# A change to a kernel

A Trainium2 kernel in raw Bass. Each change is traced through the code before it is run; then its result is given, and at the end why.

## The inputs

From the reference program:

~~~python
D_MODEL = 1024
BATCH = 1
SEQ = 512
DEPTH = 2
N_MEM = 256
NORM_EPS = 1e-6
ROPE_THETA = 500000.0
HEAD_DIM = 64
ROT_DIM = HEAD_DIM // 4
BLOCK = 128
LRU_WIDTH = D_MODEL
LRU_HEADS = 4
LRU_HEAD_DIM = LRU_WIDTH // LRU_HEADS
CONV_WIDTH = 4
LRU_C = 8.0
B_HEADS = 8
B_WIDTH = B_HEADS * HEAD_DIM
DILATED_PATTERN = ((128, 1), (512, 4), (2048, 16))
C_HEADS = 16
C_KV_HEADS = 2
C_WINDOW = 128
C_Q_WIDTH = C_HEADS * HEAD_DIM
C_KV_WIDTH = C_KV_HEADS * HEAD_DIM
C_QKV = C_Q_WIDTH + 2 * C_KV_WIDTH
XA_HEADS = 4
XA_HEAD_DIM = 128
XA_WIDTH = XA_HEADS * XA_HEAD_DIM
D_FF = -(-8 * D_MODEL // (3 * 256)) * 256
AB_IN = 2 * LRU_WIDTH + 3 * B_WIDTH
AB_SPLITS = (LRU_WIDTH, 2 * LRU_WIDTH, 2 * LRU_WIDTH + B_WIDTH, 2 * LRU_WIDTH + 2 * B_WIDTH)
AB_OUT = LRU_WIDTH + B_WIDTH
N_EVEN = (DEPTH + 1) // 2
N_ODD = DEPTH // 2
NEG = -1e30
kernel_name = "hybrid_rglru_dilated_swa_sink_block"
~~~

The reference program's inputs, by name, type and shape:

~~~text
x: float32 [1, 512, 1024]
mem: float32 [1, 256, 1024]
mix_norm: float32 [2, 1024]
ab_w_in: float32 [1, 1024, 3584]
lru_conv_w: float32 [1, 4, 1024]
lru_conv_b: float32 [1, 1024]
lru_wa: float32 [1, 4, 256, 256]
lru_ba: float32 [1, 4, 256]
lru_wx: float32 [1, 4, 256, 256]
lru_bx: float32 [1, 4, 256]
lru_lambda: float32 [1, 1024]
ab_w_out: float32 [1, 1536, 1024]
c_w_qkv: float32 [1, 1024, 1280]
c_b_qkv: float32 [1, 1280]
c_sinks: float32 [1, 16]
c_w_out: float32 [1, 1024, 1024]
c_b_out: float32 [1, 1024]
xa_norm: float32 [2, 1024]
xa_mem_norm: float32 [2, 1024]
xa_wq: float32 [2, 1024, 512]
xa_wkv: float32 [2, 1024, 1024]
xa_wo: float32 [2, 512, 1024]
ffn_norm: float32 [2, 1024]
ffn_w_gate_up: float32 [2, 1024, 5632]
ffn_w_down: float32 [2, 2816, 1024]
final_norm: float32 [1024]
~~~

## The kernel

This version passes the check below. Parts that the changes do not touch are left out, as marked.

~~~python
import concourse.bass as bass
from concourse import mybir
from contextlib import ExitStack
F32 = mybir.dt.float32
F32R = mybir.dt.float32r
ALU = mybir.AluOpType
ACT = mybir.ActivationFunctionType
AX = mybir.AxisListType
P = 128
T = 512
D = 1024
DB = D // P
# ... lines 13 to 18 left out
HD = 64
# ... lines 20 to 26 left out
SLOTS = 4
CHUNK = (12, 10)
# ... lines 29 to 65 left out
ROT = HD // 4
# ... lines 67 to 121 left out
def trunk(nc, x, mem, w_in, w_gates, w_out0, w_qkv, w_out1, xa_wq, xa_wkv, xa_wo, w_gate_up, w_down,
          vectors, gains, mask0, mask1, rope_cos, rope_sin, identity, out):
    ctx = ExitStack()
    with ctx:
# ... lines 126 to 144 left out
        w_hi = at("w_hi", [P, SLOTS, 2, 512], F32R, z_wh)
        w_lo = at("w_lo", [P, SLOTS, 2, 512], F32R, z_raw)
# ... lines 147 to 188 left out
        quad_v = at("quad_v", [P, 2, 4, 4, P], F32, z_x)
        quad_v_lo = at("quad_v_lo", [P, 2, 4, 4, P], F32R, z_x)
        copied = {n: at(f"copied_{n}", [P, QHALF], F32, z_mv + 1024 * i) for i, n in enumerate(("c1", "c5", "u2", "u3"))}
        gain = at("gain", [P, D], F32, z_y + 8192)
        row_sq = at("row_sq", [P, 2 * TB, BANK], F32, z_zh)
        y_out = at("y_out", [P, TB, D], F32, z_zl)
        sq = at("sq", [P, 2, T], F32, z_const)
        acc = at("acc", [P, T], F32, z_const + 4096)
        rstd = at("rstd", [P, T], F32, z_const + 6144)
        ident = at("ident", [P, P], F32, z_const + 8192)
        ones_r = at("ones_r", [P, P], F32R, z_const + 8704)
        ones = ones_r[:].bitcast(F32)
        vec = at("vec", [P, NCOL], F32, z_const + 9216)
        z_small = z_const + 9216 + (4 * NCOL + 31) // 32 * 32
        small = at("small", [P, 8 * 8], F32, z_small)
        neg_sinks = at("neg_sinks", [P, C_HEADS], F32, z_small + 32)
        root = at("root", [P, 1], F32, z_small + 4640)
        stat = at("stat", [P, 3, 6, TB], F32, z_small + 256)
        cos_t = at("cos_t", [P, T], F32, z_small + 544)
        sin_t = at("sin_t", [P, T], F32, z_small + 2592)
        rms_tok = at("rms_tok", [P, 2 * TB], F32, z_small + 4672)
        stat0 = at("stat0", [P, 3, 5, 2 * TB], F32, z_small + 4704)
        mem_rstd = at("mem_rstd", [P, M], F32, z_small + 5184)
        rms_q = at("rms_q", [P, 2 * TB], F32, z_small + 6208)
        acc_hi, acc_lo = at("acc_hi", [P, T], F32R, z_const + 6144), at("acc_lo", [P, T], F32R, z_const + 4096)
        assert z_small + 6240 <= nc.sbuf_usable_end, (z_small + 6240, nc.sbuf_usable_end)
        ps = ctx.enter_context(nc.psum_tensor("ps", [P, 8, BANK], F32))
        flat = ps[:, :, :].rearrange("p b n -> p (b n)")
        def bank(group, m):
            return (group % 2) * 4 + m
        def quad_block(q, i, j, lo=False):
            return (quad_raw_lo if lo else quad_raw)[:, 2 * (q % 2) + i - 1, :, P * (j - 1):P * j]
        def kind_full(q, i):
            if i in (1, 2):
                return quad_block(q, i, 1)
            if i == 3:
                return quad_block(q, 2, 2)
            return quad_v[:, q % 2, {5: 0, 6: 1, 7: 2, 4: 3}[i]]
        def kind_lo(q, i):
            if i in (1, 2):
                return quad_block(q, i, 1, True)
            if i == 3:
                return quad_block(q, 2, 2, True)
            return quad_v_lo[:, q % 2, {5: 0, 6: 1, 7: 2, 4: 3}[i]]
        def kind_hi(i):
            return quad_hi[:, KIND_SLOT[i]]
        def runs():
            return [(l, c) for l in (0, 1) for c in (0, 1)]
        AFTER_RUN = {UNIT0[f"down{l}{c}"] + j: (QUAD0[l, c] + QUADS[c], j) for l, c in runs() for j in range(SLOTS)}
        def last_unit_done(eng, l, c):
            if c == 0:
                eng.wait_ge(s_ff, 4 * PLAIN * (l + 1))
            else:
                eng.wait_ge(s_done, TOLD[f"down{l}0"] + DB)
        def slot_left(eng, l, c, slot):
            if slot < SLOTS - 1:
                eng.wait_ge(s_used, UNIT0[f"down{l}{c}"] if slot == 2 else UNIT0[f"down{l}{c}"] - SLOTS + slot + 2)
            else:
                last_unit_done(eng, l, c)
        def sem(name):
            return ctx.enter_context(nc.semaphore(name))
        def v(name, m=0, n=1):
            return vec[:, COL[name] + m:COL[name] + m + n]
        s_ident, s_vec, s_rope, s_mask = [sem(n) for n in ("s_ident", "s_vec", "s_rope", "s_mask")]
        s_x = [sem(f"s_x_quarter{i}") for i in range(QUARTERS)]
        s_x1 = sem("s_x_second_tile")
        s_mem = sem("s_mem")
        s_raw = [sem(f"s_raw{i}") for i in range(SLOTS)]
        s_raw_first = [sem("s_first_raw_left"), sem("s_first_raw_right")]
        s_hi_first = sem("s_first_high_half")
        s_begun = sem("s_weight_begun")
        s_hi = sem("s_weight_hi")
        s_lo = sem("s_weight_lo")
        s_lo_first = sem("s_weight_lo_first_half")
        s_used = sem("s_weight_used")
        s_free = [sem("s_banks_free0"), sem("s_banks_free1")]
        s_done = sem("s_projected_tiles")
# ... lines 266 to 271 stand in the diff
        s_v, s_wh, s_wl = sem("s_weight_sums"), sem("s_quad_weight_hi"), sem("s_quad_weight_lo")
        s_p, s_cp, s_c = sem("s_products"), sem("s_copied"), sem("s_quarters")
        s_q_silu, s_q_prod, s_q_hi = sem("s_quad_silu"), sem("s_quad_prod"), sem("s_quad_f_hi")
        s_h = sem("s_h")
        s_sq = sem("s_sq")
        s_acc = sem("s_acc")
        s_ach, s_acl = sem("s_acc_hi"), sem("s_acc_lo")
        s_zh = sem("s_z_hi")
        s_zl = sem("s_z_lo")
        s_sum = sem("s_sum")
        s_rms = sem("s_rms")
        s_diag = sem("s_token_rstd_diagonal")
        s_tok_sum, s_tok_rms, s_tok = sem("s_token_sum"), sem("s_token_rms"), sem("s_token_rstd")
        s_qk = sem("s_qk_scaled")
        s_rstd = sem("s_rstd")
        s_dve, s_act = sem("s_dve_chain"), sem("s_act_chain")
        s_const = sem("s_const")
        s_xp, s_c0, s_xc = sem("s_x_scaled"), sem("s_conv_first"), sem("s_conv")
        s_xch, s_xcl = sem("s_conv_hi"), sem("s_conv_lo")
        s_y_done, s_y, s_yg = sem("s_y_done"), sem("s_y_scaled"), sem("s_gelu")
        s_sp_e, s_sp = sem("s_exp_lambda"), sem("s_softplus")
        s_gate, s_gx = sem("s_gate_i"), sem("s_gated_input")
        s_at, s_lq, s_ls = sem("s_decay"), sem("s_one_minus_a2"), sem("s_input_scale")
        s_rec, s_rech, s_recl = sem("s_rec"), sem("s_rec_hi"), sem("s_rec_lo")
        s_v0 = sem("s_v0")
        s_qkv1, s_qkv1b, s_q1_done = sem("s_qkv1"), sem("s_qkv1_biased"), sem("s_q1_done")
        s_pack, s_spread = [sem(f"s_pack{i}") for i in range(3)], [sem(f"s_spread{i}") for i in range(3)]
        s_rot = sem("s_packs_rotated")
        s_v1p, s_v1 = sem("s_v1_turned"), sem("s_v1")
        s_ms = sem("s_mem_rms")
        s_mh, s_ml = sem("s_mem_hi"), sem("s_mem_lo")
        s_xh, s_xl = sem("s_cross_hi"), sem("s_cross_lo")
        s_pth = sem("s_prob_turned_hi")
        s_rows, s_fin_o = [sem("s_rows_left"), sem("s_rows_right")], [sem("s_final_left"), sem("s_final_right")]
        s_gained, s_mean = sem("s_left_gained"), sem("s_left_mean")
        s_out = sem("s_out")
        ATTN = {}
        xattn_sems = {"s_" + s: sem(f"s_xattn_{s}")
                      for s in ("scores", "max", "read", "exp", "rden", "prob", "turned", "pt", "head", "o_hi", "o_lo", "filler")}
        for name in ("xattn0", "xattn1"):
            a = dict(name=name, heads=XH, before=XH * int(name[-1]), **xattn_plan(), **xattn_sems)
            a["bank"] = lambda i, g=GROUP0[name]: (i + 4 * (g % 2)) % 8
            a["o_banks"] = [a["bank"](i) for i in (6, 7)]
            a["prob"] = [at(f"prob_{name}{i}", [P, a["width"]], F32, z_zh + 4 * a["width"] * i) for i in range(3)]
            z_turned = z_zh + 12 * a["width"]
            homes = [z_turned, z_turned + 8 * a["t_width"], z_x]
            a["prob_th"] = [at(f"prob_th_{name}{i}", [P, a["t_width"]], F32R, o) for i, o in enumerate(homes)]
            a["prob_tl"] = [at(f"prob_tl_{name}{i}", [P, a["t_width"]], F32R, o + 4 * a["t_width"]) for i, o in enumerate(homes)]
            assert z_turned + 16 * a["t_width"] <= z_raw
            ATTN[name] = a
        mx = dict(name="mixer", before=0, **mixer_plan())
        mx_bank = lambda i, g=GROUP0["mixer"]: (i + 4 * (g % 2)) % 8
        mx["s_banks"], mx["k_banks"] = [mx_bank(0), mx_bank(1)], [mx_bank(2), mx_bank(3)]
        mx["t_banks"], mx["o_banks"] = [mx_bank(4), mx_bank(5)], [mx_bank(6), mx_bank(7)]
        wide = 4 * mx["width"]
        early = [z_fh, z_fh + wide, z_fh + 2 * wide, z_fl]
        mx["prob"] = [at(f"prob_mixer{n}", [P, mx["width"]], F32, o)
                      for n, o in enumerate(early + early[:2] + [z_zh + 4 * wide, z_zh + 5 * wide])]
        early = [z_fl + wide, z_fl + 2 * wide]
        mx["prob_t"] = [at(f"prob_t_mixer{n}", [P, mx["width"]], F32, o)
                        for n, o in enumerate(early + early + [z_zh + wide * i for i in range(4)])]
        assert 3 * wide <= 4 * DB * T and z_zh + 6 * wide <= z_raw
        for s in ("scores", "max", "exp", "rden", "prob", "turned", "pt_dve", "pt_act", "head", "o_hi", "o_lo",
                  "filler", "filled"):
            mx["s_" + s] = sem(f"s_mixer_{s}")
        def wait_copied(eng, n, c):
            if c == 0:
                eng.wait_ge(mx["s_pt_dve"], n + 1)
            else:
                eng.wait_ge(mx["s_pt_act"], 2 * n + c)
        def turns_of(s):
            if 4 <= s < STEPS + 4:
                return [((s - 4) // 3, *divmod(k, 3)) for k in (2 * ((s - 4) % 3), 2 * ((s - 4) % 3) + 1)]
            return []
        def output_of(s):
            return (s - 7) // 3 if 7 <= s < STEPS + 7 and s % 3 == 1 else None
        wn = dict(name="window", before=0, **window_plan())
# ... lines 349 to 368 left out
        def loop(eng, count, body):
            if count == 1:
                body(0)
            elif count > 1:
                with eng.Fori(0, count) as i:
                    body(i)
        def free_needed(group):
            return 4 * (group // 2)
        block = ctx.enter_context(nc.Block())
        @block.sync
        def _(sp):
# ... lines 380 to 383 left out
            def unit(u, parts):
# ... lines 385 to 389 left out
                elif u_static >= SLOTS:
                    sp.wait_ge(s_used, u - SLOTS + 2)
                for lo, hi, src in parts:
                    sp.dma_start(raw[:, u_static % SLOTS, :, lo:hi], src).then_inc(s_raw[u_static % SLOTS], 32 // len(parts))
            def rows(w, r0, col, n=512):
                return w[r0:r0 + 2 * P, bass.ds(col, n)].rearrange("(a p) n -> p a n", p=P)
            def stream(name, w, units, col0=0, first=0, count=None, order=None):
                n = GROUPS[name] if count is None else count
                u0 = UNIT0[name] + first * units
                def body(i):
                    keep = seen[0]
                    for j in range(units):
                        unit(u0 + units * i + j, [(0, 512, rows(w, 2 * P * (order[j] if order else j), (first + i) * 512 + col0))])
                    seen[0] = keep + units
                if units % SLOTS == 0:
                    loop(sp, n, body)
                    seen[0] = u0 + n * units
# ... lines 407 to 409 left out
            def ff(l, c):
# ... lines 411 to 419 left out
                for n in range(QUADS[c]):
                    q = QUAD0[l, c] + n
                    col = f0 + 256 * (n // 2 + (0 if c else PLAIN)) + D_FF * (n % 2)
                    for half in range(2):
# ... lines 424 to 426 left out
                        elif half == 0:
# ... lines 428 to 434 left out
            def keys_rest():
                sp.wait_ge(s_qkv1b, 5)
                for e, r in enumerate((slice(0, HD - ROT), slice(HD + ROT, P))):
                    for half, to in enumerate((slice(0, HD - ROT), slice(HD + ROT, P))):
                        sp.dma_start(k1[to, e, :], k1_in[r, :]).then_inc(s_spread[0], 16)
            def keys_turned():
                sp.wait_ge(s_rot, 3)
                row = 32 * PACKS[0].index(DB)
                for e in range(2):
                    for to in (slice(HD - ROT, HD), slice(HD, HD + ROT)):
# ... lines 445 to 465 left out
            for i in range(Y_UNITS):
                if i == 0:
                    for t in range(4):
                        sp.wait_ge(s_qk, 4 + t + 1)
                        sp.dma_start(pack0[1][32 * t:32 * t + 32, :], k0[HD - ROT:HD + ROT, t, :]).then_inc(s_pack[1], 16)
                if i == 2:
                    sp.wait_ge(s_rot, 2)
                    for t in range(4):
                        sp.dma_start(k0[HD - ROT:HD + ROT, t, :], pack0[1][32 * t:32 * t + 32, :]).then_inc(s_spread[1], 16)
# ... lines 475 to 509 left out
            for t in range(TB):
                for half in range(2):
                    c = slice(half * BANK, (half + 1) * BANK)
                    if (t, half) == (TB - 1, 0):
                        continue
# ... lines 515 to 518 left out
        def _(pool):
            def normalise(a, n):
                pool.wait_ge(a["s_rden"], a["before"] + n + 1)
# ... lines 522 to 544 left out
            def high_part(u, slot, u_static=None):
                if u_static in AFTER_RUN:
                    quads, j = AFTER_RUN[u_static]
                    pool.wait_ge(s_p, DONE[quads - 1, (5, 2, 3, 4)[j]])
                pool.wait_ge(s_raw[slot], (u - slot + SLOTS) * (32 // SLOTS))
                pool.sem_inc(s_begun, 1)
                pool.tensor_scalar(w_hi[:, slot], raw[:, slot], 1.0, 1.0, ALU.mult, ALU.mult).then_inc(s_hi, 1)
            def high(u0, u1):
                while u0 < u1 and (u0 % SLOTS or u0 in AFTER_RUN):
                    high_part(u0, u0 % SLOTS, u0)
                    u0 += 1
                def body(i):
                    for j in range(SLOTS):
                        high_part(i * SLOTS + (u0 + j), j)
                loop(pool, (u1 - u0) // SLOTS, body)
                for u in range(u0 + (u1 - u0) // SLOTS * SLOTS, u1):
                    high_part(u, u % SLOTS)
            first = UNIT0["mixer"]
            for side in range(2):
                c = slice(256 * side, 256 * side + 256)
                pool.wait_ge(s_raw_first[side], 16)
                pool.sem_inc(s_begun, 1)
                pool.tensor_scalar(w_hi[:, 0, 0, c], raw[:, 0, 0, c], 1.0, 1.0, ALU.mult, ALU.mult).then_inc(s_hi_first, 1)
            pool.wait_ge(s_hi, FIRST_UNITS)
            high(FIRST_UNITS, first + 2)
            for s in range(STEPS + 2):
                if s % 3 == 0 and s:
                    normalise_pair(s // 3 - 1, first + s + 2)
                else:
                    high(first + s + 2, first + s + 3)
            at_unit = first + STEPS + 4
            for name in ("xattn0", "xattn1"):
                if name == "xattn1":
                    first = UNIT0["window"]
                    high(at_unit, first + 5)
                    normalise_window(0, 0)
                    high(first + 5, first + 6)
                    normalise_window(0, 1)
                    normalise_window(1, 0)
                    high(first + 6, first + 7)
                    normalise_window(1, 1)
                    high(first + 7, first + 8)
                    normalise_window(2, 0)
                    normalise_window(2, 1)
                    normalise_window(3, 0)
                    high(first + 8, first + 9)
                    normalise_window(3, 1)
                    normalise_window(4, 0)
                    normalise_window(4, 1)
                    normalise_window(5, 0)
                    normalise_window(5, 1)
                    high(first + 9, first + 10)
                    normalise_window(6, 0)
                    normalise_window(6, 1)
                    normalise_window(7, 0)
                    normalise_window(7, 1)
                    at_unit = first + 10
                first = UNIT0[name]
                high(at_unit, first + 4)
                for n in range(XH - 1):
                    normalise(ATTN[name], n)
                high(first + 4, first + 5)
                normalise(ATTN[name], XH - 1)
                high(first + 5, first + 8)
                at_unit = first + 8
                l = int(name[-1])
                for c in range(2):
                    high(at_unit, UNIT0[f"down{l}{c}"])
                    at_unit = UNIT0[f"down{l}{c}"]
            high(at_unit, UNITS)
        @block.tensor
        def _(pe):
            def product(o, half, kk, c0, c1, rhi, rlo, start, stop, unit_starts):
                whi, wlo = w_hi[:, half, kk, c0:c1], w_lo[:, half, kk, c0:c1]
                ins = pe.matmul(o, whi, rhi, start=start, stop=False)
                if unit_starts:
# ... lines 621 to 628 stand in the diff
                        (m, kk) for m in range(4) for kk in range(2)]
                    if j == 0:
                        if g_static >= 2:
# ... lines 632 to 637 stand in the diff
                            before(k)
                        if hook and (j, x_) == (hook_at or (min(2, units - 1), 4)):
                            hook()
                        if (j, x_) in hooks:
                            hooks[j, x_]()
                        hi, lo = rhs(k)
                        ins = product(ps[:, bank(g_static, m), 0:n], half, kk, P * m, P * (m + 1), hi, lo,
                                      k == 0, k == 2 * units - 1, x_ == 0 and not (attention_told and j == 0))
                        if j == units - 1 and kk == 1:
                            ins.then_inc(done, 1)
            def opening():
                for k in range(DB):
                    j, kk = divmod(k, 2)
                    zh, zl = z_hi[:, k, :], z_lo[:, k, :]
                    if k == DB - 1:
                        token_sums()
                    if k == 0:
                        pe.wait_ge(s_hi_first, 1)
                    else:
                        pe.wait_ge(s_hi, j + 1)
                    pe.wait_ge(s_zh, k + 1)
                    for m in range(4):
                        if k == 0 and m == 2:
                            pe.wait_ge(s_hi_first, 2)
                        ins = pe.matmul(ps[:, m, :], w_hi[:, j, kk, P * m:P * (m + 1)], zh, start=k == 0, stop=False)
                        if m == 0 and kk == 0:
                            ins.then_inc(s_used, 1)
                    if k == 0:
                        pe.wait_ge(s_lo_first, 1)
                    else:
                        pe.wait_ge(s_lo, j + 1)
                    for m in range(4):
                        pe.matmul(ps[:, m, :], w_lo[:, j, kk, P * m:P * (m + 1)], zh, start=False, stop=False)
                    pe.wait_ge(s_zl, k + 1)
                    for m in range(4):
                        ins = pe.matmul(ps[:, m, :], w_hi[:, j, kk, P * m:P * (m + 1)], zl, start=False, stop=k == DB - 1)
                        if k == DB - 1:
                            ins.then_inc(s_done, 1)
            def stage(name, units, rhs, done, ready=None, norm=None, first=0):
                g0, u0, ng = GROUP0[name], UNIT0[name], GROUPS[name]
                hook = (lambda: (memory_sum if norm == "mem" else norm_sum)(norm, g0 + 1)) if norm else None
                if norm == "mix0":
                    opening()
                    group(g0 + 1, g0 + 1, u0 + units, u0 + units, units, rhs, done, hooks={
                        (0, 1): token_rows, (0, 4): lambda: pe.wait_ge(s_tok_rms, 1),
                        (0, 6): lambda: pe.wait_ge(s_rms, NORM["mix0"] + 1)})
                    return
                group(g0, g0, u0, u0, units, rhs, done, before=ready, hook=hook, first=first, only=ng == 1,
                      hook_at={"mem": (3, 4), "ffn1": (2, 5)}.get(norm))
                if norm == "mem":
                    pe.wait_ge(s_ms, 8)
                elif norm and ng > 1:
                    pe.wait_ge(s_rms, NORM[norm] + 1)
                rest, at_g, at_u = ng - 1, g0 + 1, u0 + units
                def body(i):
                    for s in range(2):
                        group(at_g + s, at_g + s + 2 * i, at_u + units * s, at_u + units * s + 2 * units * i,
                              units, rhs, done)
                if 2 * units % SLOTS == 0:
                    if rest // 2:
# ... lines 698 to 707 stand in the diff
                                       attention_told=told)
            def norm_sum(norm, g):
                if norm in SPLIT:
                    pe.wait_ge(s_acl, SPLIT[norm] + 1)
                else:
                    pe.wait_ge(s_acc, NORM[norm] + 1)
                pe.wait_ge(s_free[g % 2], free_needed(g))
                if norm[:2] == "xa":
                    for t in range(TB):
                        ins = pe.matmul(ps[:, bank(g, 3), t:t + 1], acc[:, t * P:(t + 1) * P], ones[:, 0:1],
                                        start=True, stop=True)
                    ins.then_inc(s_sum, 1)
                    return
                pe.matmul(ps[:, bank(g, 3), :], ones_r[:], acc_hi[:], start=True, stop=False)
                pe.matmul(ps[:, bank(g, 3), :], ones_r[:], acc_lo[:], start=False, stop=True).then_inc(s_sum, 1)
            g_sum = GROUP0["in_x"] + 1
            def token_sums():
                pe.wait_ge(s_acc, NORM["mix0"] + 1)
                for t in range(TB):
                    ins = pe.matmul(ps[:, bank(g_sum, 2), t:t + 1], acc[:, t * P:(t + 1) * P], ones[:, 0:1],
                                    start=True, stop=True)
                ins.then_inc(s_tok_sum, 1)
            def token_rows():
                pe.wait_ge(s_diag, TB)
                pe.matmul(ps[:, bank(g_sum, 3), :], ones[:], acc[:], start=True, stop=True).then_inc(s_sum, 1)
            def memory_sum(norm, g):
                pe.wait_ge(s_ms, 5)
                pe.wait_ge(s_free[g % 2], free_needed(g))
                pe.matmul(ps[:, bank(g, 2), 0:M], ones[:], mem_rstd[:], start=True, stop=True)
                for t in range(MB):
                    ins = pe.matmul(ps[:, bank(g, 3), t:t + 1], mem_rstd[:, t * P:(t + 1) * P], ones[:, 0:1],
                                    start=True, stop=True)
                ins.then_inc(s_ms, 1)
            def z(k):
                return z_hi[:, k, :], z_lo[:, k, :]
            def f(k):
                return f_hi[:, k, :], f_lo[:, k, :]
            def zf(k):
                return zf_hi[:, k, :], zf_lo[:, k, :]
            def quad_product(l, q, i, o, start):
                first_of_layer = q == QUAD0[l, 0]
                if first_of_layer:
                    pe.wait_ge(s_zql, 7 * l + Z_LOWS.index(i) + 1)
                pe.wait_ge(s_wl, LOW[q, i])
                for k in range(4):
                    whi, wlo = kind_hi(i)[:, k, :], kind_lo(q, i)[:, k, :]
                    zh, zl = zq_hi[:, i - 1, k, :], zq_lo[:, Z_SLOT[i], k, :]
                    pe.matmul(o, whi, zh, start=start and k == 0, stop=False, skip_group_check=True)
                    pe.matmul(o, whi, zl, start=False, stop=False, skip_group_check=True)
                    ins = pe.matmul(o, wlo, zh, start=False, stop=k == 3, skip_group_check=True)
                ins.then_inc(s_p, 1)
            def quads(l, c):
                g0, n_quads = GROUP0[f"quads{l}{c}"], QUADS[c]
                def home(n, i):
                    return ps[:, bank(g0 + n, i), 0:QHALF]
                def first_product(n):
                    pe.wait_ge(s_free[(g0 + n) % 2], free_needed(g0 + n))
                    quad_product(l, QUAD0[l, c] + n, 1, home(n, 0), True)
                first_product(0)
                for n in range(n_quads):
                    q = QUAD0[l, c] + n
                    a, b, d = home(n, 0), home(n, 1), home(n, 2)
                    quad_product(l, q, 5, d, True)
                    if n + 1 < n_quads:
                        quad_product(l, q, 2, b, True)
                        pe.wait_ge(s_cp, COPIED[q, "c1"])
                        quad_product(l, q, 6, a, False)
                        pe.wait_ge(s_cp, COPIED[q, "c5"])
                        quad_product(l, q, 3, d, False)
                        pe.wait_ge(s_cp, COPIED[q, "u2"])
                        quad_product(l, q, 7, a, False)
                        first_product(n + 1)
                    else:
                        pe.wait_ge(s_cp, COPIED[q, "c1"])
                        quad_product(l, q, 6, a, False)
                        quad_product(l, q, 2, b, True)
                        pe.wait_ge(s_cp, COPIED[q, "u2"])
# ... lines 785 to 791 left out
            def attention(a, l, fill, next_unit):
                g = GROUP0[a["name"]]
                pe.wait_ge(s_free[g % 2], free_needed(g))
                def scores(n):
# ... lines 796 to 798 left out
                    if n >= 2:
                        pe.wait_ge(a["s_read"], a["before"] + n - 1)
                    b0 = BANK * (a["bank"](0) + 2 * (n % 2))
                    for i, k0_, nk, c in a["scores"]:
# ... lines 803 to 806 left out
                        if n == 0 and i == 0:
                            ins.then_inc(s_used, 1)
# ... lines 809 to 811 left out
                def turns(n):
                    pe.wait_ge(a["s_prob"], a["before"] + n + 1)
                    if n >= 1:
                        pe.wait_ge(a["s_pt"], 2 * (a["before"] + n))
                    t0 = a["bank"](4) * BANK
                    for src, dst in a["turns"]:
                        ins = pe.transpose(flat[:, t0 + dst:t0 + dst + P], a["prob"][n % 3][:, src:src + P], ident[:])
                        if n == 2 and (src, dst) == a["turns"][0]:
                            ins.then_inc(s_used, 1)
                    ins.then_inc(a["s_turned"], 1)
                def values(n):
                    pe.wait_ge(a["s_pt"], 2 * (a["before"] + n + 1))
                    if n >= 2:
                        pe.wait_ge(a["s_o_lo"], a["before"] + n - 1)
                    for j, src, q0_, nq, start in a["values"]:
                        if n == 0:
                            pe.wait_ge(s_xl, 8 * l + 6 + j + 1)
                        o, c = ps[:, a["o_banks"][n % 2], q0_:q0_ + nq], slice(P * n, P * (n + 1))
# ... lines 830 to 852 left out
            def memory_keys(l, units, halves=(0, 1)):
                a, u0 = (mx, UNIT0["mixer"] + Y_UNITS) if l == 0 else (wn, UNIT0["window"] + Q_UNITS)
                for j in units:
# ... lines 856 to 858 left out
                    for m in [2 * e + i for e in halves for i in range(2)]:
                        o = ps[:, a["k_banks"][m // 2], (m % 2) * M:(m % 2 + 1) * M]
                        for kk in range(2):
                            k = 2 * j + kk
                            mh, ml = mem_hi[l][:, k, :], mem_lo[l][:, k, :]
                            whi, wlo = w_hi[:, half, kk, P * m:P * (m + 1)], w_lo[:, half, kk, P * m:P * (m + 1)]
                            ins = pe.matmul(o, whi, mh, start=k == 0 and m % 2 == 0, stop=False, skip_group_check=True)
                            if m == 0 and kk == 0:
                                ins.then_inc(s_used, 1)
# ... lines 868 to 871 left out
            def memory_values(l, j, tiles=range(MB)):
# ... lines 873 to 876 left out
                for t in tiles:
                    o = ps[:, a["o_banks"][t], :]
                    for kk in range(2):
                        k = 2 * j + kk
                        mh, ml = mem_h[:, k, t * P:(t + 1) * P], mem_l[:, k, t * P:(t + 1) * P]
                        ins = pe.matmul(o, mh, w_hi[:, half, kk, :], start=k == 0, stop=False)
                        if j and t == 0 and kk == 0:
                            ins.then_inc(s_used, 1)
                        pe.matmul(o, mh, w_lo[:, half, kk, :], start=False, stop=False)
                        ins = pe.matmul(o, ml, w_hi[:, half, kk, :], start=False, stop=k == DB - 1)
# ... lines 887 to 895 left out
            for hd in range(LRU_HEADS):
                g, u0 = GROUP0["gates"] + hd, UNIT0["gates"] + hd
                group(g, g, u0, u0, 1, lambda k: f(2 * hd + k), s_done,
                      before=lambda k: pe.wait_ge(s_xcl, 2 * hd + k + 1))
            stage("in_k", 4, z, s_done)
            def values_by_token():
                g, u0 = GROUP0["in_v"], UNIT0["in_v"]
                pe.wait_ge(s_free[g % 2], free_needed(g))
                for j in range(4):
                    pe.wait_ge(s_lo, u0 + j + 1)
                    slot = (u0 + j) % SLOTS
                    for t in range(TB):
                        o = ps[:, bank(g, t), :]
                        for kk in range(2):
                            k = 2 * j + kk
                            zh, zl = z_hi[:, k, t * P:(t + 1) * P], z_lo[:, k, t * P:(t + 1) * P]
                            ins = pe.matmul(o, zh, w_hi[:, slot, kk, :], start=k == 0, stop=False)
                            if t == 0 and kk == 0:
                                ins.then_inc(s_used, 1)
                            pe.matmul(o, zh, w_lo[:, slot, kk, :], start=False, stop=False)
                            ins = pe.matmul(o, zl, w_hi[:, slot, kk, :], start=False, stop=k == DB - 1)
# ... lines 917 to 919 left out
            def mixer_scores(s):
# ... lines 921 to 926 left out
                for i in mx["chunks"][c]:
                    c0 = mx["start"][i] - mx["base"][c]
                    for e in range(2):
                        r = slice(HD * e, HD * e + HD)
# ... lines 931 to 935 left out
            def mixer_turns(p, e, c):
# ... lines 937 to 945 left out
                for x_, (i, j, src) in enumerate(mx["blocks"][c]):
                    ins = pe.transpose(ps[:, mx["t_banks"][k % 2], P * x_:P * (x_ + 1)], mx["prob"][n][:, src:src + P],
                                       ident[:])
                ins.then_inc(mx["s_turned"], 1)
            def mixer_values(p):
# ... lines 951 to 955 left out
                for x_, (i, j, src) in enumerate(blocks):
                    for e in range(2):
                        n = 2 * p + e
                        ins = pe.matmul(ps[HD * e:HD * e + HD, mx["o_banks"][p % 2], P * i:P * (i + 1)],
                                        v0[:, j, HD * n:HD * n + HD], mx["prob_t"][n][:, src:src + P], start=x_ == 0,
                                        stop=x_ == len(blocks) - 1)
                ins.then_inc(mx["s_head"], 1)
            def half_columns(a, u0, i, done, s_taken, taken, tiles=(0, 1)):
                u, t, j = u0 + i, i // 2, i % 2
                pe.wait_ge(s_lo, u + 1)
                for m in tiles:
# ... lines 967 to 972 left out
                    if j:
                        ins.then_inc(done, 1)
# ... lines 975 to 983 left out
            out0_unit = ahead(*out0, told=False)
            pe.wait_ge(s_free[GROUP0["mixer"] % 2], free_needed(GROUP0["mixer"]))
            for s in range(STEPS + 5):
# ... lines 987 to 994 left out
                elif s < STEPS:
# ... lines 996 to 1001 left out
            for l in (0, 1):
                if l:
# ... lines 1004 to 1018 left out
                    def window_scores(p, c):
# ... lines 1020 to 1022 left out
                        x_ = 2 * p + c
                        if x_:
                            pe.wait_ge(wn["s_max"], 2 * x_)
                        for i in wn["chunks"][c]:
                            c0 = wn["start"][i] - wn["base"][c]
                            for e in range(2):
                                r = slice(HD * e, HD * e + HD)
# ... lines 1030 to 1034 left out
                    def window_turns(p, e, c):
# ... lines 1036 to 1043 left out
                        for x_, (i, j, src) in enumerate(wn["blocks"][c]):
                            ins = pe.transpose(ps[:, wn["t_banks"][c], P * x_:P * (x_ + 1)], wn["prob"][n][:, src:src + P],
                                               ident[:])
                        ins.then_inc(wn["s_turned"], 1)
                    def window_values(p):
# ... lines 1049 to 1053 left out
                        for x_, (i, j, src) in enumerate(blocks):
                            for e in range(2):
                                n = 2 * p + e
                                ins = pe.matmul(ps[HD * e:HD * e + HD, wn["o_banks"][p % 2], P * i:P * (i + 1)],
                                                v1[:, j, HD * (p // 4):HD * (p // 4) + HD], wn["prob_t"][n][:, src:src + P],
                                                start=x_ == 0, stop=x_ == len(blocks) - 1)
# ... lines 1060 to 1073 left out
                    out1_unit = ahead(*out1, told=False)
# ... lines 1075 to 1154 left out
                xo = (f"xo{l}", 2, f, s_done, lambda k: pe.wait_ge(ax["s_o_lo"], ax["before"] + k + 1))
# ... lines 1156 to 1171 left out
            def rows_of_unit(half, j, t):
# ... lines 1173 to 1175 left out
                for kk in range(2):
                    k = 2 * j + kk
# ... lines 1178 to 1180 left out
                    whi, wlo = w_hi[:, u % SLOTS, kk, :], w_lo[:, u % SLOTS, kk, :]
                    ins = pe.matmul(o, fh, whi, start=False, stop=False, skip_group_check=True)
                    if t == 0 and kk == 0:
                        ins.then_inc(s_used, 1)
# ... lines 1185 to 1200 left out
        def _(dve):
            chain = Chain(dve, s_dve)
            link = chain.link
            told = [0]
            def low_part(u, u_static):
                slot = u_static % SLOTS
                dve.wait_ge(s_hi, u + 1)
                dve.tensor_tensor(w_lo[:, slot], raw[:, slot], w_hi[:, slot].bitcast(F32), ALU.subtract).then_inc(s_lo, 1)
            def low_to(u1):
                for u in range(told[0], min(u1, UNITS)):
                    low_part(u, u)
                told[0] = max(told[0], min(u1, UNITS))
            def first_low(half):
                dve.wait_ge((s_hi_first, s_hi)[half], (2, 1)[half])
                dve.tensor_tensor(w_lo[:, 0, half], raw[:, 0, half], w_hi[:, 0, half].bitcast(F32),
                                  ALU.subtract).then_inc((s_lo_first, s_lo)[half], 1)
            def residual(norm, done, bias=None, group0=0, norm_next=True, units=(), between=None):
                turn = split_turns(*units) if done else {}
                to_hi, to_lo = (zf_hi, zf_lo) if norm[:3] == "ffn" else (z_hi, z_lo)
                def low(m):
# ... lines 1221 to 1225 left out
                    elif m:
# ... lines 1227 to 1237 left out
                if done:
                    low_to(turn[-1])
                for m in range(DB if done else 0):
                    dve.wait_ge(s_done, TOLD[done] + m + 1)
# ... lines 1242 to 1252 left out
                    low_to(min(turn.get(m, 0), UNITS if norm_next else units[1]))
                    if between and m == 3:
                        between()
                if norm_next:
                    for m in range(DB - 1 if done else 0, DB):
                        low(m)
                        if not done:
# ... lines 1260 to 1262 left out
                    if not done:
# ... lines 1264 to 1268 left out
                if done and norm_next:
# ... lines 1270 to 1283 left out
            def rotate(rows, tmp, tiles):
                r = slice(0, 32 * tiles)
# ... lines 1286 to 1323 left out
            def output(a, tile, k):
                dve.wait_ge(a["s_o_hi"], a["before"] + tile + 1)
                dve.tensor_tensor(f_lo[:, k, :], ps[:, a["o_banks"][tile % 2], :], f_hi[:, k, :].bitcast(F32),
                                  ALU.subtract).then_inc(a["s_o_lo"], 1)
            def attention(a, l):
                u0 = UNIT0[a["name"]]
                def maxima(n):
                    st = stat[:, n % 3]
                    dve.wait_ge(a["s_scores"], a["before"] + n + 1)
# ... lines 1333 to 1337 left out
                def denominator(n):
                    st = stat[:, n % 3]
                    dve.wait_ge(a["s_exp"], a["before"] + n + 1)
                    dve.reciprocal(st[:, 4, 0:TB], st[:, 2, 0:TB]).then_inc(a["s_rden"], 1)
                def turned(n):
                    if n >= 3:
                        dve.wait_ge(a["s_head"], a["before"] + n - 2)
                    for half in range(2):
                        dve.wait_ge(s_pth, 2 * XH * l + 2 * n + half + 1)
                        c, t0 = slice(BANK * half, BANK * (half + 1)), (a["bank"](4) + half) * BANK
# ... lines 1348 to 1378 left out
                dve.wait_ge(a["s_o_lo"], a["before"] + XH)
# ... lines 1380 to 1389 left out
            told[0] = 1
# ... lines 1391 to 1429 left out
            def qk_scaled(x_, name):
                for t in range(4):
                    scaled(x_[:, t, :], GROUP0[name], t, TOLD[name] + t + 1)
# ... lines 1433 to 1486 left out
            def mixer_maxima(s):
# ... lines 1488 to 1490 left out
                for e in range(2):
                    dve.wait_ge(mx["s_scores"], 2 * s + e + 1)
                    for i in mx["chunks"][c]:
                        s0, w, c0 = mx["start"][i], P * (i + 1), mx["start"][i] - mx["base"][c]
                        ins = dve.tensor_tensor_reduce(mx["prob"][2 * p + e][:, s0:s0 + w],
                                                       ps[:, mx["s_banks"][e], c0:c0 + w], m0[:, TB * P - w:TB * P],
                                                       -HD ** -0.5, -NEG, ALU.add, ALU.min,
# ... lines 1498 to 1561 left out
            residual("xa0", "out0", group0=GROUP0["out0"], units=(UNIT0["out0"] + 6, UNIT0["xq0"]))
            for l in (0, 1):
                if l:
                    one_over_rms("mix1")
                    wn_unit = UNIT0["window"]
                    def qkv1(dst, group, m, free=1):
                        scaled(dst, GROUP0[group], m, TOLD[group] + m + 1, free)
# ... lines 1569 to 1576 left out
                    def window_maxima(p, c):
# ... lines 1578 to 1580 left out
                        for e in range(2):
                            n = 2 * p + e
                            dve.wait_ge(wn["s_scores"], 2 * (2 * p + c) + e + 1)
                            for i in wn["chunks"][c]:
                                s0, w, c0 = wn["start"][i], wn["wide"][i], wn["start"][i] - wn["base"][c]
                                ins = dve.tensor_tensor_reduce(wn["prob"][n][:, s0:s0 + w],
                                                               ps[:, wn["s_banks"][e], c0:c0 + w], m1[:, 2 * P - w:2 * P],
                                                               -HD ** -0.5, neg_sinks[:, n:n + 1], ALU.add, ALU.min,
# ... lines 1589 to 1688 left out
                    residual("xa1", "out1", bias="b_out", group0=GROUP0["out1"],
                             units=(UNIT0["out1"] + 4, UNIT0["xq1"]))
                one_over_rms(f"xa{l}")
                attention(ATTN[f"xattn{l}"], l)
                residual(f"ffn{l}", f"xo{l}", group0=GROUP0[f"xo{l}"],
                         units=(UNIT0[f"xo{l}"] + 2, UNIT0[f"up{l}0"]))
# ... lines 1695 to 1738 left out
                def weight_sum(q, i):
# ... lines 1740 to 1744 left out
                    elif i == 2:
# ... lines 1746 to 1748 left out
                    elif i == 3:
# ... lines 1750 to 1768 left out
                def quads(c, rest, later):
# ... lines 1770 to 1792 left out
                    for n in range(n_quads):
# ... lines 1794 to 1801 left out
                        if n == 0:
                            rest()
# ... lines 1804 to 1884 left out
                residual("mix1", f"down{l}0", group0=GROUP0[f"down{l}0"], norm_next=False,
                         units=(down0 + CHUNK[0] // 2, down0 + CHUNK[0]), between=lambda: quad_begin(QUAD0[l, 1]))
                quads(1, lambda: None, lambda: None)
                down0 = UNIT0[f"down{l}1"]
                if l == 0:
                    residual("mix1", "down01", group0=GROUP0["down01"], units=(down0 + CHUNK[1] // 2, down0 + CHUNK[1]))
# ... lines 1891 to 1906 left out
        def _(act):
            def weight_high(u):
                act.wait_ge(s_raw[u % SLOTS], 32 * (u // SLOTS + 1))
                if u == 0:
                    act.activation(w_hi[:, 0, 1], raw[:, 0, 1], ACT.Copy).then_inc(s_hi, 1)
                else:
                    act.activation(w_hi[:, u % SLOTS], raw[:, u % SLOTS], ACT.Copy).then_inc(s_hi, 1)
            def residual(norm):
# ... lines 1915 to 1923 left out
                for m in range(DB):
# ... lines 1925 to 1935 left out
                    elif m:
# ... lines 1937 to 1978 left out
            def output(a, tile, k):
                act.wait_ge(a["s_head"], a["before"] + tile + 1)
                act.activation(f_hi[:, k, :], ps[:, a["o_banks"][tile % 2], :], ACT.Copy).then_inc(a["s_o_hi"], 1)
            def attention(a, l):
                def exps(n):
                    st = stat[:, n % 3]
                    act.wait_ge(a["s_max"], a["before"] + n + 1)
                    if n >= 3:
                        act.wait_ge(a["s_turned"], a["before"] + n - 2)
# ... lines 1988 to 1992 left out
                    act.wait_ge(a["s_exp"], a["before"] + n + 1)
                    act.nop().then_inc(a["s_read"], 1)
                def turned(n):
                    act.wait_ge(a["s_turned"], a["before"] + n + 1)
                    if n >= 3:
                        act.wait_ge(a["s_head"], a["before"] + n - 2)
# ... lines 1999 to 2051 left out
            def qk_gathered(i, x_):
                for t in range(4):
                    act.wait_ge(s_qk, 4 * i + t + 1)
                    act.dma_start(pack0[i][32 * t:32 * t + 32, :], x_[HD - ROT:HD + ROT, t, :]).then_inc(s_pack[i], 16)
            def qk_spread(i, x_):
                act.wait_ge(s_rot, i + 1)
                for t in range(4):
                    act.dma_start(x_[HD - ROT:HD + ROT, t, :], pack0[i][32 * t:32 * t + 32, :]).then_inc(s_spread[i], 16)
# ... lines 2060 to 2133 left out
            for l in (0, 1):
                if l:
                    def bias(t, n, x_):
                        act.wait_ge(s_qkv1, n)
                        act.activation(x_, x_, ACT.Identity, bias=v("b_qkv", t)).then_inc(s_qkv1b, 1)
# ... lines 2139 to 2141 left out
                    def gather(t, biased):
# ... lines 2143 to 2145 left out
                        act.dma_start(pack[g % 2][row:row + 32, :], tile[HD - ROT:HD + ROT, :]).then_inc(s_pack[g], 16)
                    def spread(g):
                        act.wait_ge(s_rot, 2 + g + 1)
                        for t in PACKS[g]:
                            row = slot(t)[1]
                            if t < DB:
                                act.dma_start(q1[HD - ROT:HD + ROT, t, :], pack[g % 2][row:row + 32, :]).then_inc(s_spread[g], 16)
# ... lines 2153 to 2269 left out
                def quads(c, rest, later):
# ... lines 2271 to 2290 left out
                    for n in range(n_quads):
# ... lines 2292 to 2302 left out
                        if n == 0:
                            rest()
# ... lines 2305 to 2364 left out
def tables():
# ... lines 2366 to 2378 left out
    rot = HD // 4
# ... lines 2380 to 2383 left out
    root_hd = np.float32(HD ** 0.5)
    return dict(mask0=mask0 * root_hd, mask1=mask1 * root_hd, rope_cos=cos16.astype(np.float32),
                rope_sin=sin16.astype(np.float32), identity=np.eye(P, dtype=np.float32))
def kernel(**inputs):
# ... lines 2388 to 2393 left out
    side = np.concatenate([np.arange(ROT, HD), np.arange(ROT), np.arange(HD, P)])
# ... lines 2395 to 2417 left out
~~~

## The check

Each version is built for the chip and then run in the instruction-level simulator with its race detector on. The run must end, and the outputs must be finite and agree with the reference within bounds. A version can fail by a data race, a semaphore race, a deadlock, NaN or inf, wrong values, a read of memory that it has not written, or a refusal by the build. The simulator fills memory that was never written with NaN and refuses most reads of bytes that still belong to an earlier tile.

## Change 1, to the kernel above

~~~diff
--- before.py
+++ after.py
@@ -266,6 +266,7 @@
         s_ff = sem("s_ff_tiles")
         s_ff_gate, s_ff_silu, s_ff_up = sem("s_ff_gate"), sem("s_ff_silu"), sem("s_ff_up")
         s_ff_prod, s_ff_hi, s_ff_lo = sem("s_ff_prod"), sem("s_ff_hi"), sem("s_ff_lo")
+        s_half = [sem("s_lower_rows"), sem("s_upper_rows")]
         s_zs = sem("s_z_scaled")
         s_zqh, s_zql = sem("s_quad_z_hi"), sem("s_quad_z_lo")
         s_qraw = [sem(f"s_quad_raw{i}") for i in range(SLOTS)]
@@ -621,8 +622,9 @@
                     ins.then_inc(s_used, 1)
                 pe.matmul(o, whi, rlo, start=False, stop=False)
                 return pe.matmul(o, wlo, rhi, start=False, stop=stop)
+            halves_told = [0]
             def group(g_static, g, u0_static, u0, units, rhs, done, n=T, before=None, hook=None, first=0, last=None,
-                      attention_told=False, only=False, hook_at=None, hooks={}):
+                      attention_told=False, only=False, hook_at=None, hooks={}, split=False):
                 for j in range(first, units if last is None else last):
                     rows_first = before and not (only and j == units - 1)
                     order = [(m, kk) for kk in range(2) for m in range(4)] if rows_first else [
@@ -632,6 +634,31 @@
                             pe.wait_ge(s_free[g_static % 2], 4 * (g_static // 2) + (g - g_static) * 2)
                     pe.wait_ge(s_lo, u0 + j + 1)
                     half = (u0_static + j) % SLOTS
+                    if split and not hook and not hooks and not before:
+                        for x_ in range(4):
+                            if j or x_ >= 2:
+                                pe.wait_ge(s_half[0], halves_told[0] - (j < units - 1 or x_ < 3))
+                                pe.wait_ge(s_half[1], halves_told[0] - (j < units - 1 or x_ < 3))
+                            told = j < units - 1 or x_ < 2
+                            halves_told[0] += told
+                            for kk in range(2):
+                                k = 2 * j + kk
+                                hi, lo = rhs(k)
+                                for y_ in range(3):
+                                    for e in range(2):
+                                        m = (x_ + 2 * (1 - e)) % 4
+                                        r = slice(HD * e, HD * e + HD)
+                                        w = (w_lo if y_ == 2 else w_hi)[r, half, kk, P * m:P * (m + 1)]
+                                        ins = pe.matmul(ps[:, bank(g_static, m), 0:n], w, (lo if y_ == 1 else hi)[r],
+                                                        start=k == 0 and y_ == 0 and x_ < 2,
+                                                        stop=k == 2 * units - 1 and y_ == 2 and x_ >= 2)
+                                        if x_ == kk == y_ == e == 0 and not (attention_told and j == 0):
+                                            ins.then_inc(s_used, 1)
+                                        if j == units - 1 and kk == 1 and y_ == 2 and (x_ == 3 or (x_ == 2 and e == 0)):
+                                            ins.then_inc(done, 1 + e)
+                                        elif told and kk == 1 and y_ == 2:
+                                            ins.then_inc(s_half[e], 1)
+                        continue
                     for x_, (m, kk) in enumerate(order):
                         k = 2 * j + kk
                         if before and m == 0:
@@ -698,10 +725,10 @@
                         loop(pe, rest // 2, body)
                     if rest % 2:
                         group(at_g + rest - 1, at_g + rest - 1, at_u + units * (rest - 1),
-                              at_u + units * (rest - 1), units, rhs, done)
+                              at_u + units * (rest - 1), units, rhs, done, split=True)
                 else:
                     for s in range(rest):
-                        group(at_g + s, at_g + s, at_u + units * s, at_u + units * s, units, rhs, done)
+                        group(at_g + s, at_g + s, at_u + units * s, at_u + units * s, units, rhs, done, split=True)
             def ahead(name, units, rhs, done, ready, told=True):
                 g0, u0 = GROUP0[name], UNIT0[name]
                 return lambda j: group(g0, g0, u0, u0, units, rhs, done, before=ready, first=j, last=j + 1,
~~~

### Trace

1. The hunks in order.
- Hunk 1: `s_half = [sem("s_lower_rows"), sem("s_upper_rows")]`, two new semaphores; no memory.
- Hunk 2: `halves_told = [0]`, a build-time counter, and the parameter `split=False` on `group`.
- Hunk 3: a new branch in `group`. It cuts each 128-row product into two 64-row products on partitions 0-63 (e=0) and 64-127 (e=1). It touches `w_hi`, `w_lo`, the rhs, the four banks `bank(g_static, m)`, and `s_used`, `done`, `s_half`.
- Hunk 4: `split=True` on the odd trailing group of `stage` and on its `else` groups.

2. Reach of the branch. The condition is `split and not hook and not hooks and not before`. The two calls with `split=True` pass none of the three, so the branch is taken. Neither call lies inside `loop(pe, rest // 2, body)`, and both have g equal to g_static. The Python counter `halves_told` therefore advances once per emitted step and matches the run-time count. A stage with one group has rest 0 and emits nothing new.

3. Bank schedule from `m = (x_ + 2 * (1 - e)) % 4`:
- x_=0: e=0 to bank 2, e=1 to bank 0.
- x_=1: e=0 to bank 3, e=1 to bank 1.
- x_=2: e=0 to bank 0, e=1 to bank 2.
- x_=3: e=0 to bank 1, e=1 to bank 3.

Every bank gets both halves of K once per unit. Each half carries kk=0,1 and y_=0,1,2, that is hi·hi, hi·lo and lo·hi, the same three terms as `product`. The sum is complete.

4. Do the two row halves ever write one bank at once? The Trainium skill's PSUM page says different row tiles must not access the same bank at the same time and leaves that to software. Within a step the banks differ by two, and adjacent steps share none: step 0 uses {2,0}, step 1 uses {3,1}. Only steps two apart share banks, so the waits must cover step s-2 on both sides.

5. Those waits with base B, units=4.
- j=0, x_=0 and 1: no wait; the counter goes to B+2.
- j=0, x_=2: waits for B+2-1 = B+1 on both, so step 0 is done; banks 0 and 2 are safe.
- j=0, x_=3: B+3-1 = B+2, so step 1 is done.
- j=1, x_=0: B+4-1 = B+3, so step 2 is done; bank 2 was last written by e=1 there.
- j=3 (last), x_=0: B+12-1 = B+11, the previous unit's x_=2; x_=1: B+13-1 = B+12, its x_=3.
- j=3, x_=2: B+14-1 = B+13, this unit's x_=0. It is not told, so the counter stays at B+14.
- j=3, x_=3: the subtraction is 0, so B+14, this unit's x_=1.

All conflicts are covered. Each told step increments each `s_half[e]` once, at kk=1, y_=2, its last product. The total is B+14 and no wait exceeds it, so no hang arises from PE waiting on itself. With units=1 the same arithmetic gives B+1 and B+2.

6. Start and stop flags. Start needs k==0, y_==0, x_<2: bank 2 by e=0 and bank 0 by e=1 at x_=0, banks 3 and 1 at x_=1. That is one start per bank, issued first there. The other half at x_>=2 arrives without start, after the wait of step 5, and adds. The output spans 128 partitions, so the start clears all quadrants. Stop falls once per bank at x_=2 or 3 of the last k. A start in one bank does not touch another, since the zero region is one bank.

7. `done` counts. Increments in issue order: x_=2 e=0 gives 1 (bank 0 final), x_=3 e=0 gives 1 (bank 1 final), x_=3 e=1 gives 2 (bank 3 final, and bank 2 from the same row half earlier). The total is 4, as in the old loop. Consumers such as `dve.wait_ge(s_done, TOLD[done] + m + 1)` find bank 0 at 1, bank 1 at 2, and banks 2 and 3 at 4. The other half of bank 0 (e=1, x_=0) is complete by the wait before x_=2.

8. Could the e=1 increment of 2 land before the e=0 increments, so that a wait for 1 or 2 passes early? The TensorE page states that matmuls are monotone in start and end, row tiles included, and that an increment on the last tile is sound. The e=1 increment is issued last. The printed mixer has the same form: `dve.wait_ge(mx["s_scores"], 2 * s + e + 1)` waits on one semaphore per half, with scores sliced by `HD * e`; its increment lines are left out. By the stated order this closes, with a remainder of doubt about how the detector treats row tiles.

9. Weight slots. `s_used` rises on the first e=0 product of unit j, while x_=3, e=1 of unit j-1 reads partitions 64-127 of the previous slot and need not have been waited for. SP's `sp.wait_ge(s_used, u - SLOTS + 2)` then permits a refill of `raw`, which shares its place with `w_lo`. Does the increment cover that read? Only completion in program order covers it, and that is the order cited in step 8. One increment per unit remains, since `x_ == kk == y_ == e == 0` is met once. The read side is as before: `pe.wait_ge(s_lo, u0 + j + 1)` precedes the branch.

10. First writes to the banks. The old order reached bank 0 first; now banks 2 and 0 come first. `norm_sum` puts its sum in `bank(g0 + 1, 3)`, `memory_sum` in banks 2 and 3 of that group. Does the new branch overtake their readers? `stage` waits `s_ms` 8 or `s_rms` NORM+1 before the rest groups, and the `s_free` wait at j==0 counts all four banks of the earlier group. No earlier protection came from the bank order itself.

11. Operand legality. Weights are `[64, 128]` at partition 0 or 64, the rhs is `[64, 512]` at the same start, both F32R as before; the output is one full bank of 512 fp32. Row starts of 0 and 64 are allowed positions. `hi[r]` gives fewer indices than dimensions, as `w_hi[:, slot]` does. No instruction receives two increments: `s_used` needs kk=0, the others kk=1, and the last two are an if/elif. The two extra semaphores come out of the 256 on the core, of which some are reserved; the present use cannot be totalled from the printed lines.

12. Weighing. Bank conflicts are closed by the two-step waits, values by the complete sum and the single start, hangs by the count B+14. The riskiest access is the e=1 weight read at the end of a unit against the refill released by an e=0 increment, together with the mixed `done` increments. Both rest on matmuls completing in program order, which the TensorE page states. The forecast is that the version passes; a race report over row halves is the chief alternative.

Verdict before the run: it passes the check (chance of passing: 75 in 100).

### Result

The version passed the check. It also gave the right result on a Trainium2 chip.

## Why change 1 passed

A near version failed with a data race:

~~~text
PsumBankConflict: PSUM bank conflict (core 0): PE WRITE(ps) and the earlier PE WRITE(ps) both use PSUM bank 1, partitions 0-31, and nothing orders them: the earlier instruction is PE instruction #1481 and engine PE is only synchronized with PE instructions through #1469. PSUM collision: two Tensor Engine matmuls from different row tiles (stationary operands at SBUF partitions 64 and 0, tiling mode 64x128) write the same PSUM bank quadrant (partitions 0-127 and 0-127) without ordering. The PE array runs different row tiles of one tiling mode concurrently; on trn2 this is NRT error 1004 (PSUM_COLLISION) at 4 or more fp32 columns per matmul and silently wrong sums at 1-2 columns.
[cut]
~~~

From that version to this one:

~~~diff
--- before.py
+++ after.py
@@ -638,6 +638,6 @@
                         for x_ in range(4):
                             if j or x_ >= 2:
-                                pe.wait_ge(s_half[0], halves_told[0] - 1)
-                                pe.wait_ge(s_half[1], halves_told[0] - 1)
+                                pe.wait_ge(s_half[0], halves_told[0] - (j < units - 1 or x_ < 3))
+                                pe.wait_ge(s_half[1], halves_told[0] - (j < units - 1 or x_ < 3))
                             told = j < units - 1 or x_ < 2
                             halves_told[0] += told
~~~

The weakest place is the last unit. There `told = j < units - 1 or x_ < 2` makes step `x_ == 2` leave `halves_told[0]` unchanged. At `x_ == 3` the row halves write banks 1 (e=0) and 3 (e=1), which step `x_ == 1` wrote from the opposite halves. The subtracted boolean `(j < units - 1 or x_ < 3)` is 0 there. With four units and base B the waits ask for B+14, which includes step `x_ == 1`.

The near version always subtracted 1. At that point it asked for B+13, which reaches only step `x_ == 0`. The message fits: bank 1, stationary operands at partitions 64 and 0, the earlier write being PE #1481 and PE synchronized only through #1469. Those ids lie 12 apart, and a step issues 2*2*3 = 12 matmuls. So #1469 is likely the last product of `x_ == 0` and #1481 that of `x_ == 1`, e=1; the message does not print the steps.

The rule is that different row tiles of one tiling mode must not write one bank quadrant unordered. The message and the PSUM page both state it. Everywhere else one step fewer suffices, since the step just before uses the other two banks.

The trace in hindsight. Step 5 decided it: its B+13 at `x_=2` and B+14 at `x_=3` recount correctly, and the near version differs in exactly that last wait.

Step 2 is false in "advances once per emitted step": in the last unit steps `x_ == 2` and `x_ == 3` do not advance `halves_told`, as step 5 itself uses, and the near version fell over exactly that.

Step 4 is false in "Only steps two apart share banks": every even distance shares them, for example `x_=0` of successive units, four steps apart. The cumulative waits cover those too.

Step 9 takes the place of `raw` from a left-out line. Steps 8 and 9 rest on the TensorE page's statement that matmuls start and end in program order. The result settles that the detector accepts the single `done` semaphore with increments from both row halves, and the `s_used` release. Step 11's open semaphore total is settled as well: the build accepted the two new ones.

To carry over. When a full-array matmul is split into two row tiles that swap PSUM banks, recount each wait that follows a step which does not increment its semaphore: a constant distance behind the counter falls one step short there.
